# A change to a kernel

A Trainium2 kernel in Tile. Each change is traced through the code before it is run; then its result is given, and at the end why.

## The inputs

From the reference program:

~~~python
D_MODEL = 2048
BATCH = 1
SEQ = 256
DEPTH = 1
ATTN_HEADS = 8
HEAD_DIM = 128
ATTN_WIDTH = ATTN_HEADS * HEAD_DIM
CONV_WIDTH = D_MODEL // 2
CONV_K = 3
MOBA_BLOCK = 256
MOBA_TOP_K = 3
QUERY_CHUNK = 64
D_FF = 4 * D_MODEL
PLE_DIM = 256
RMS_EPS = 1e-6
IN_SIZES = (ATTN_WIDTH, ATTN_WIDTH, ATTN_WIDTH, CONV_WIDTH, CONV_WIDTH, CONV_WIDTH, D_MODEL, D_MODEL)
IN_COLS = sum(IN_SIZES)
N_MIXERS = 2
N_META = 16
CONV_WIDTH_2 = 31
HEAD_DIM_2 = 64
N_HEADS = D_MODEL // HEAD_DIM_2
N_KV_HEADS = N_HEADS // 8
GROUP = N_HEADS // N_KV_HEADS
WINDOW = 128
BLOCK = 128
N_BUCKETS = 32
MAX_DISTANCE = 128
D_FF_2 = ((8 * D_MODEL + 3 * 256 - 1) // (3 * 256)) * 256
QKV_WIDTH = (N_HEADS + 2 * N_KV_HEADS) * HEAD_DIM_2
LN_EPS = 1e-5
NEG_INF = -1e30
_drawn_inputs = setup_inputs
def setup_inputs(seed=0):
    out = dict(first_inputs(seed))
    for name, value in second_inputs(seed + 1).items():
        if name != "x":
            out[name + "_2"] = value
    return out
def setup_inputs(seed=0):
    import zlib
    import numpy as np
    out = dict(_drawn_inputs(seed))
    spreads = {}
    factors = {'g_q': 8.0,
     'g_k': 8.0,
     'g_ple': 8.0,
     'conv_b_in_2': 4.461,
     'conv_b_dw_2': 2.784,
     'conv_ln_g_2': 4.317,
     'conv_ln_b_2': 4.998,
     'conv_b_out_2': 3.063,
     'norm_mix_pre_2': 4.579,
     'norm_mix_post_2': 5.173,
     'norm_ffn_pre_2': 4.368,
     'norm_ffn_post_2': 6.367}
    for name, (base, spread) in spreads.items():
        noise = np.random.default_rng([zlib.crc32(name.encode()), seed]).standard_normal(out[name].shape)
        drawn = base * np.exp(spread * noise) if base else spread * noise
        out[name] = jnp.asarray(drawn.astype(out[name].dtype))
    for name, factor in factors.items():
        out[name] = (out[name] * factor).astype(out[name].dtype)
    return out
~~~

## The kernel

This version passes the check below.

~~~python
from contextlib import ExitStack
import numpy as np
import concourse.bass as bass
import concourse.tile as tile
from concourse import mybir
from concourse.masks import make_identity
F32 = mybir.dt.float32
F32R = mybir.dt.float32r
BF16 = mybir.dt.bfloat16
AF = mybir.ActivationFunctionType
ALU = mybir.AluOpType
AX = mybir.AxisListType
PSUM = bass.MemoryType.PSUM
P = 128
S = 256
D = 2048
KT = D // P
C = 512
NC4 = D // C
META = 16
SM = S + META
NH = 8
FF1 = 8192
FF2 = 5632
RMS_EPS = 1e-6
LN_EPS = 1e-5
TAPS = 31
PAD = TAPS - 1 - META
BIG = 3.0e38
ROWS = {}
def _rows():
    at = 0
    for name, n in (
        ("g_mix", 16), ("g_mlp", 16), ("g_ple", 16), ("g_pre", 16), ("ln_g", 16), ("ln_b", 16),
        ("g_fpre", 16), ("b_in", 32), ("b_dw", 16), ("g_q", 1), ("g_k", 1), ("w_conv", 24),
        ("w_dw", TAPS * 16),
    ):
        ROWS[name] = at
        at += n
    return at
NROWS = _rows()
NTAB = -(-NROWS // P)
W_CG_CHUNKS = [8, 9, 10, 11, 6, 7, 12, 13, 14, 15, 16, 17, 18, 19]
FF2_GROUPS = [(0, 8), (8, 8), (16, 6)]
CW = 256
POOL_TAPS, POOL_TAPS_LAST, PE_TAPS_LAST, LATE_TAPS = 4, 7, 16, 8
class Act(list):
    def __init__(self, tiles):
        super().__init__(tiles)
        self.pending = []
        self.ahead = 2
    def need(self, k):
        while self.pending and self.pending[0][0] <= k + self.ahead:
            self.pending.pop(0)[1]()
class Kernel:
    RAW, HL, LEAD = 3, 5, 3
    def __init__(self, ctx, tc, a):
        self.tc, self.nc, self.a = tc, tc.nc, a
        pool = lambda name, bufs, **kw: ctx.enter_context(tc.tile_pool(name=name, bufs=bufs, **kw))
        self.const = pool("const", 1)
        self.rawp = pool("raw", self.RAW)
        self.hlp = pool("hl", self.HL)
        self.actp = pool("act", 4)
        self.m8p = pool("m8", 4)
        self.t2p = pool("t2", 4)
        self.smp = pool("sm", 2)
        self.accp = pool("acc", 4, space=PSUM)
        self.tpp = pool("tp", 2, space=PSUM)
        self.auxp = pool("aux", 2, space=PSUM)
        self.units = []
        self.n_loaded = self.n_split = self.n_taken = 0
        self.raws, self.parts, self.halves = {}, {}, []
        self.todo = []
        self.limit = 1 << 30
        self.lead = self.LEAD
        self.pool_lo = set()
    def plan(self, ap, half_units=2, pool_lo=False):
        u = len(self.units)
        self.units.append((ap, half_units))
        for i in range(half_units):
            if pool_lo:
                self.pool_lo.add(len(self.halves))
            self.halves.append((u, i))
    def plan_pair(self, ap0, ap1, pool_lo=(False, False)):
        at = len(self.halves)
        self.plan(ap0, pool_lo=pool_lo[0])
        self.plan(ap1, pool_lo=pool_lo[1])
        h, on = self.halves[at:], [at + i in self.pool_lo for i in range(4)]
        self.halves[at:] = [h[0], h[2], h[1], h[3]]
        self.pool_lo -= set(range(at, at + 4))
        self.pool_lo |= {at + i for i, j in enumerate((0, 2, 1, 3)) if on[j]}
    def load(self):
        u = self.n_loaded
        if u >= len(self.units):
            return
        ap, n = self.units[u]
        raw = self.rawp.tile([P, 2 * 1024], F32, name=f"raw{u}", tag="raw")
        self.raws[u] = raw
        self.nc.sync.dma_start(raw[:, :n * 1024], ap)
        self.n_loaded += 1
    def split(self):
        i = self.n_split
        if i >= len(self.halves):
            return
        u, j = self.halves[i]
        while self.n_loaded <= u:
            self.load()
        raw = self.raws[u][:, j * 1024:(j + 1) * 1024]
        hi = self.hlp.tile([P, 1024], F32R, name=f"hi{i}", tag="hi")
        lo = self.hlp.tile([P, 1024], F32R, name=f"lo{i}", tag="lo")
        self.nc.scalar.activation(hi, raw, AF.Copy)
        eng = self.nc.gpsimd if i in self.pool_lo else self.nc.vector
        eng.tensor_tensor(lo, raw, hi.bitcast(F32), op=ALU.subtract)
        self.parts[i] = (hi, lo)
        self.n_split += 1
        if self.n_split < len(self.halves):
            while self.n_loaded < min(len(self.units), min(u for u, _ in self.halves[self.n_split:self.n_split + 3]) + self.RAW):
                self.load()
    def take(self):
        i = self.n_taken
        while self.n_split <= min(i + self.lead, self.limit - 1, len(self.halves) - 1):
            self.split()
        self.n_taken += 1
        due = [f for n, f in self.todo if n <= i]
        self.todo = [(n, f) for n, f in self.todo if n > i]
        for f in due:
            f()
        return self.parts.pop(i)
    def fill(self):
        while self.n_split < min(self.n_taken + self.LEAD, len(self.halves)):
            self.split()
    def later(self, n, f):
        self.todo.append((self.n_taken + n - 1, f))
    def flush(self):
        while self.todo:
            todo, self.todo = self.todo, []
            for _, f in todo:
                f()
    def small(self, tag, n=8, bufs=None):
        return self.smp.tile([P, n], F32, name=tag, tag=tag, **({"bufs": bufs} if bufs else {}))
    def t2(self, name):
        return self.t2p.tile([P, C], F32, name=name, tag="t2")
    def rows(self, name, i, n=1):
        at = ROWS[name] + i
        return self.tab[:, at:at + n]
    def sumsq(self, x, out, parts=P):
        junk = self.smp.tile([P, C], BF16, name="junk", tag="junk", bufs=1)
        self.nc.scalar.activation(junk[:parts, :x.shape[-1]], x, AF.Square, accum_out=out)
    def rstd(self, sums, out, power=-0.5, count=D, eps=RMS_EPS):
        parts, n = out.shape[0], out.shape[1]
        v = self.small("rs_v")[:parts]
        if sums.shape[-1] > n:
            self.nc.vector.reduce_sum(v[:, :n], sums, axis=AX.X)
            sums = v[:, :n]
        self.nc.vector.tensor_scalar(v[:, :n], sums, 1.0 / count, eps, op0=ALU.mult, op1=ALU.add)
        e = self.mhalf if power == -0.5 else self.mone
        self.nc.gpsimd.tensor_tensor(out, v[:, :n], e[:parts, :n], op=ALU.pow)
    def new_act(self, name, halves=2):
        return Act([self.actp.tile([P, 8, 2, SM], F32R, name=f"{name}{i}", tag="act") for i in range(halves)])
    def put(self, act, kt, off, src, n=1, scale=None, width=S):
        t = act[kt // 8]
        k = kt % 8
        hi = t[:, k:k + n, 0, off:off + width]
        lo = t[:, k:k + n, 1, off:off + width]
        if n == 1:
            hi, lo = t[:, k, 0, off:off + width], t[:, k, 1, off:off + width]
        if scale is None:
            self.nc.scalar.activation(hi, src, AF.Copy)
            self.nc.vector.tensor_tensor(lo, src, hi.bitcast(F32), op=ALU.subtract)
        else:
            self.nc.scalar.activation(hi, src, AF.Copy, scale=scale)
            self.nc.vector.scalar_tensor_tensor(lo, src, scale, hi.bitcast(F32), op0=ALU.mult, op1=ALU.subtract)
    def turn(self, srcs, act, kt0, gain, off=0):
        tps = []
        for jj in range(2):
            tp = self.tpp.tile([P, 2, S], F32, name="tp", tag="tp")
            for j in range(2):
                for h in range(2):
                    k = 2 * jj + j
                    self.nc.tensor.transpose(tp[:, j, h * P:(h + 1) * P], srcs[h][:, k * P:(k + 1) * P], self.ident)
            tps.append(tp)
        for j in range(2):
            for jj in range(2):
                k = kt0 + 2 * jj + j
                self.put(act, k, off, tps[jj][:, j, :], scale=self.rows(gain, k))
    def acc(self, name="acc"):
        return [self.accp.tile([P, C], F32, name=f"{name}{h}", tag="acc") for h in range(2)]
    def gemm(self, act, k0, nk, *outs, last=True):
        mm = self.nc.tensor.matmul
        for kk in range(0, nk, 2):
            for out in outs:
                act.need(k0 + kk)
                hi, lo = self.take()
                for j in range(2):
                    k = k0 + kk + j
                    act.need(k)
                    t, kq = act[k // 8], k % 8
                    st, en = kk + j == 0, last and kk + j == nk - 1
                    w_hi, w_lo = hi[:, j * C:(j + 1) * C], lo[:, j * C:(j + 1) * C]
                    for h in range(2):
                        s = slice(h * P, (h + 1) * P)
                        mm(out[h], t[:, kq, 0, s], w_hi, start=st, stop=False)
                        mm(out[h], t[:, kq, 0, s], w_lo, start=False, stop=False)
                        mm(out[h], t[:, kq, 1, s], w_hi, start=False, stop=en)
    def gemm_t(self, act, nk, n=1):
        mm = self.nc.tensor.matmul
        outs = [[self.accp.tile([P, 2, S], F32, name=f"acct{b}", tag="acc") for b in range(2)] for _ in range(n)]
        for kk in range(0, nk, 4):
            for out in outs:
                act.need(kk)
                hi, lo = self.take()
                for j in range(4):
                    k = kk + j
                    act.need(k)
                    x = act[k // 8][:, k % 8, :, :S]
                    for b in range(2):
                        c = slice(j * CW + b * P, j * CW + (b + 1) * P)
                        if k == 0:
                            mm(out[b], hi[:, c], x, start=True, stop=False)
                            mm(out[b][:, 0], lo[:, c], x[:, 0], start=False, stop=False)
                        else:
                            mm(out[b][:, 0], lo[:, c], x[:, 0], start=False, stop=False)
                            mm(out[b], hi[:, c], x, start=False, stop=k == nk - 1)
        ts = []
        for out in outs:
            t = self.t2("gt").rearrange("p (b s) -> p b s", b=2)
            for b in range(2):
                self.nc.scalar.activation(t[:, b], out[b][:, 1], AF.Copy)
            for b in range(2):
                self.nc.vector.tensor_tensor(t[:, b], out[b][:, 0], t[:, b], op=ALU.add)
            ts.append(t)
        return ts if n > 1 else ts[0]
    def bcast(self, rows):
        out = self.auxp.tile([P, len(rows), S], F32, name="bc", tag="aux")
        n = len(rows)
        for h in range(2):
            dg = self.smp.tile([P, 384], F32, name="dg", tag="w", bufs=5)
            for i, r in enumerate(rows):
                self.nc.vector.tensor_scalar(dg[:, i * P:(i + 1) * P], self.ident, r[:, h:h + 1], None, op0=ALU.mult)
            self.nc.tensor.matmul(out[:, :, h * P:(h + 1) * P], self.ones,
                                  dg[:, :n * P].rearrange("p (a b) -> p a b", a=n), start=True, stop=True)
        return out
    def over2(self, row):
        return row.unsqueeze(1).to_broadcast([P, 2, S])
    def setup(self):
        nc, a = self.nc, self.a
        warm = self.small("warm")
        nc.gpsimd.memset(warm, 0.0)
        nc.scalar.activation(warm, warm, AF.Copy)
        self.res = self.const.tile([P, 2, D], F32, name="res")
        x = a["x"].rearrange("(h p) d -> p h d", p=P)
        self.tab = self.const.tile([P, NTAB * P], F32, name="tab")
        raw = self.m8p.tile([P, 2064], F32, name="tab_raw", tag="m8")
        full = NROWS // P
        nc.scalar.dma_start(raw[:, :P], a["table"][:P, :])
        for n in range(NC4):
            nc.sync.dma_start(self.res[:, :, n * C:(n + 1) * C], x[:, :, n * C:(n + 1) * C])
            u, i = divmod(n, 2)
            if i == 0:
                self.raws[u] = self.rawp.tile([P, 2 * 1024], F32, name=f"raw{u}", tag="raw")
                self.n_loaded += 1
            c = slice(i * 1024, (i + 1) * 1024)
            nc.sync.dma_start(self.raws[u][:, c], self.units[u][0][:, c])
        nc.scalar.dma_start(raw[:, P:full * P].rearrange("p (i c) -> p i c", c=P),
                            a["table"][P:full * P, :].rearrange("(i p) c -> p i c", p=P))
        n = NROWS - full * P
        if n:
            nc.scalar.dma_start(raw[:n, full * P:(full + 1) * P], a["table"][full * P:, :])
        self.tab_raw = raw
        self.load()
        self.ident = self.const.tile([P, P], F32, name="ident")
        make_identity(nc, self.ident)
        self.ones = self.const.tile([P, P], F32, name="ones")
        nc.gpsimd.memset(self.ones, 1.0)
        self.mhalf = self.const.tile([P, 8], F32, name="mhalf")
        nc.gpsimd.memset(self.mhalf, -0.5)
        self.mone = self.const.tile([P, 8], F32, name="mone")
        nc.gpsimd.memset(self.mone, -1.0)
        self.mask = self.const.tile([P, P], F32, name="mask")
        nc.gpsimd.memset(self.mask, BIG)
        nc.gpsimd.affine_select(self.mask, self.mask, pattern=[[-1, P]], compare_op=ALU.is_ge, fill=-BIG, base=0,
                                channel_multiplier=1)
    def table(self, first, last):
        nc = self.nc
        tp = self.auxp.tile([P, C], F32, name="tp", tag="aux")
        for i in range(first, last):
            n = min(P, NROWS - i * P)
            nc.tensor.transpose(tp[:, (i - first) * P:(i - first) * P + n], self.tab_raw[:n, i * P:(i + 1) * P],
                                self.ident[:n, :n])
        w = min(last * P, NROWS) - first * P
        nc.vector.tensor_copy(self.tab[:, first * P:first * P + w], tp[:, :w])
    def chunk(self, t, n):
        return [t[:, h, n * C:(n + 1) * C] for h in range(2)]
    def stats(self, n, tag="stat"):
        if n == 0:
            self.stat = self.smp.tile([P, 2, NC4], F32, name=tag, tag="stat")
        for h in range(2):
            self.sumsq(self.res[:, h, n * C:(n + 1) * C], self.stat[:, h, n:n + 1])
    def row_scale(self, name, power=-0.5):
        r = self.const.tile([P, 2], F32, name=name)
        self.rstd(self.stat, r, power)
        return r
    def project_in(self):
        nc = self.nc
        xT = self.new_act("xT")
        r1 = self.const.tile([P, 2], F32, name="r1")
        self.lead = 1
        self.table(0, 1)
        self.split()
        def part(n):
            self.turn(self.chunk(self.res, n), xT, 4 * n, "g_mix")
            if n == 0:
                for i in range(1, NTAB, 4):
                    self.later(2, lambda i=i: self.table(i, min(i + 4, NTAB)))
            self.later(2, lambda: self.stats(n))
            if n == NC4 - 1:
                self.later(2, lambda: self.rstd(self.stat, r1))
                self.lead = self.LEAD
        xT.pending = [(4 * n, lambda n=n: part(n)) for n in range(NC4)]
        qk = self.actp.tile([P, 2, NH, S], F32, name="qk", tag="act")
        for i in range(4):
            ps = self.acc()
            self.gemm(xT, 0, KT, ps)
            if i == 0:
                g = self.rows("g_q", 0)
                nc.vector.tensor_scalar(g, g, float(P) ** -0.5, None, op0=ALU.mult)
            self.qk_norm(ps, r1, qk[:, i // 2], 4 * (i % 2), "g_q" if i < 2 else "g_k")
        v = self.m8p.tile([P, 2, 1024], F32, name="v", tag="m8")
        for i in range(2):
            ps = self.acc()
            self.gemm(xT, 0, KT, ps)
            for h in range(2):
                nc.scalar.activation(v[:, h, i * C:(i + 1) * C], ps[h], AF.Copy, scale=r1[:, h:h + 1])
        self.oT = self.new_act("oT", 1)
        for h in range(NH):
            self.later(1 + 3 * h, lambda h=h: self.attend(h, qk, v))
        bc = self.bcast([r1])
        r1b = self.smp.tile([P, S], F32, name="r1b", tag="bc", bufs=2)
        nc.vector.tensor_copy(r1b, bc[:, 0])
        r1s = self.smp.tile([P, S], F32, name="r1s", tag="bc", bufs=2)
        nc.vector.tensor_tensor(r1s, r1b, r1b, op=ALU.mult)
        cc = self.m8p.tile([P, 8, S], F32, name="cc", tag="m8")
        for i in range(4):
            t = self.gemm_t(xT, KT)
            nc.vector.tensor_tensor(cc[:, 2 * i:2 * i + 2], t, self.over2(r1s), op=ALU.mult)
        uT = self.m8p.tile([P, 8, S + 2], F32, name="uT", tag="m8")
        nc.gpsimd.memset(uT[:, :, 0:2], 0.0)
        cv = self.m8p.tile([P, 8, S], F32, name="cv", tag="m8")
        for i in range(4):
            t = self.gemm_t(xT, KT)
            nc.vector.tensor_tensor(uT[:, 2 * i:2 * i + 2, 2:2 + S], t, cc[:, 2 * i:2 * i + 2], op=ALU.mult)
            for k in range(3):
                for c in range(2 * i, 2 * i + 2):
                    w = self.rows("w_conv", k * 8 + c)
                    if k == 0:
                        nc.vector.tensor_scalar(cv[:, c], uT[:, c, 0:S], w, None, op0=ALU.mult)
                    else:
                        nc.vector.scalar_tensor_tensor(cv[:, c], uT[:, c, k:k + S], w, cv[:, c],
                                                       op0=ALU.mult, op1=ALU.add)
            nc.vector.tensor_tensor(cv[:, 2 * i:2 * i + 2], cv[:, 2 * i:2 * i + 2], self.over2(r1b), op=ALU.mult)
        self.yT = self.new_act("yT", 1)
        for i in range(4):
            t = self.gemm_t(xT, KT)
            nc.vector.tensor_tensor(t, t, cv[:, 2 * i:2 * i + 2], op=ALU.mult)
            self.put(self.yT, 2 * i, 0, t, n=2)
        self.sig = []
        for g in range(2):
            ts = [self.m8p.tile([P, 8, S], F32, name=f"sig{g}{h}", tag="m8") for h in range(2)]
            self.sig.append(ts)
            for i in range(8):
                t = self.gemm_t(xT, KT)
                nc.vector.tensor_tensor(t, t, self.over2(r1b), op=ALU.mult)
                j = 2 * i % 8
                nc.scalar.activation(ts[i // 4][:, j:j + 2], t, AF.Sigmoid)
    def qk_norm(self, ps, r1, dst, head0, gain):
        nc = self.nc
        fs = []
        for h in range(2):
            f = self.t2("f")
            nc.scalar.activation(f, ps[h], AF.Copy, scale=r1[:, h:h + 1])
            ss = self.small("qk_ss")
            for j in range(4):
                self.sumsq(f[:, j * P:(j + 1) * P], ss[:, j:j + 1])
            rs = self.small("qk_rs")
            self.rstd(ss[:, 0:4], rs[:, 0:4], count=P)
            nc.vector.tensor_tensor(f.rearrange("p (a b) -> p a b", a=4), f.rearrange("p (a b) -> p a b", a=4),
                                    rs[:, 0:4].unsqueeze(2).to_broadcast([P, 4, P]), op=ALU.mult)
            fs.append(f)
        def go():
            for jj in range(2):
                tp = self.tpp.tile([P, 2, S], F32, name="tp", tag="tp")
                for j in range(2):
                    for h in range(2):
                        k = 2 * jj + j
                        nc.tensor.transpose(tp[:, j, h * P:(h + 1) * P], fs[h][:, k * P:(k + 1) * P], self.ident)
                nc.scalar.activation(dst[:, head0 + 2 * jj:head0 + 2 * jj + 2, :], tp, AF.Copy, scale=self.rows(gain, 0))
        self.later(3, go)
    def attend(self, hd, qk, v):
        nc = self.nc
        q, k = qk[:, 0, hd], qk[:, 1, hd]
        sc = self.auxp.tile([P, 384], F32, name="sc", tag="aux")
        nc.tensor.matmul(sc[:, 0:128], q[:, 0:128], k[:, 0:128], start=True, stop=True)
        nc.tensor.matmul(sc[:, 128:384], q[:, 128:256], k, start=True, stop=True)
        pr = self.smp.tile([P, 384], F32, name="pr", tag="w", bufs=5)
        st = self.small("at_st")
        nc.vector.tensor_tensor(pr[:, 0:128], sc[:, 0:128], self.mask, op=ALU.min)
        nc.vector.tensor_copy(pr[:, 128:256], sc[:, 128:256])
        nc.vector.tensor_tensor(pr[:, 256:384], sc[:, 256:384], self.mask, op=ALU.min)
        for b, s in enumerate((slice(0, 128), slice(128, 384))):
            nc.vector.reduce_max(st[:, b:b + 1], pr[:, s], axis=AX.X)
        nc.vector.tensor_scalar(st[:, 2:4], st[:, 0:2], -1.0, None, op0=ALU.mult)
        for b, s in enumerate((slice(0, 128), slice(128, 384))):
            nc.scalar.activation(pr[:, s], pr[:, s], AF.Exp, bias=st[:, 2 + b:3 + b], accum_out=st[:, 4 + b:5 + b])
        nc.vector.reciprocal(st[:, 6:8], st[:, 4:6])
        for b, s in enumerate((slice(0, 128), slice(128, 384))):
            nc.vector.tensor_scalar(pr[:, s], pr[:, s], st[:, 6 + b:7 + b], None, op0=ALU.mult)
        def turn():
            tp = self.auxp.tile([P, 384], F32, name="pt", tag="aux")
            for i in range(3):
                nc.tensor.transpose(tp[:, i * P:(i + 1) * P], pr[:, i * P:(i + 1) * P], self.ident)
            pt = self.smp.tile([P, 384], F32, name="ptT", tag="w", bufs=5)
            nc.scalar.activation(pt, tp, AF.Copy)
            def out():
                o = self.auxp.tile([P, S], F32, name="o", tag="aux")
                c = slice(hd * P, (hd + 1) * P)
                nc.tensor.matmul(o, v[:, 0, c], pt[:, 0:256], start=True, stop=False)
                nc.tensor.matmul(o[:, 128:256], v[:, 1, c], pt[:, 256:384], start=False, stop=True)
                self.put(self.oT, hd, 0, o)
            self.later(1, out)
        self.later(2, turn)
    def merge(self):
        nc = self.nc
        mT = self.new_act("mT")
        for i in range(8):
            j = 2 * i % 8
            t = self.gemm_t(self.oT, 8)
            nc.vector.tensor_tensor(t, t, self.sig[0][i // 4][:, j:j + 2], op=ALU.mult)
            y = self.gemm_t(self.yT, 8)
            nc.vector.tensor_tensor(y, y, self.sig[1][i // 4][:, j:j + 2], op=ALU.mult)
            nc.vector.tensor_tensor(t, t, y, op=ALU.add)
            self.put(mT, 2 * i, 0, t, n=2)
        rT = self.new_act("rT")
        for n in range(NC4):
            ps = self.acc()
            self.gemm(mT, 0, KT, ps)
            self.residual(n, ps)
            self.later(2, lambda n=n: self.turn(self.chunk(self.res, n), rT, 4 * n, "g_mlp"))
        return rT
    def residual(self, n, ps, scale=None, stats=True):
        for h in range(2):
            r = self.res[:, h, n * C:(n + 1) * C]
            if scale is None:
                self.nc.vector.tensor_tensor(r, ps[h], r, op=ALU.add)
            else:
                self.nc.vector.scalar_tensor_tensor(r, ps[h], scale[:, h:h + 1], r, op0=ALU.mult, op1=ALU.add)
        if stats:
            self.stats(n)
    def mlp(self, rT):
        nc = self.nc
        r2 = self.row_scale("r2", -1.0)
        groups = FF1 // D
        for g in range(groups):
            fT = self.new_act("fT")
            for i in range(8):
                t = self.gemm_t(rT, KT)
                nc.vector.scalar_tensor_tensor(t, t, 0.0, t, op0=ALU.max, op1=ALU.mult)
                self.put(fT, 2 * i, 0, t, n=2)
            if g == groups - 1:
                pT = self.new_act("pT")
            for n in range(NC4):
                ps = self.acc()
                self.gemm(fT, 0, KT, ps)
                self.residual(n, ps, r2, stats=g == groups - 1)
                if g == groups - 1:
                    self.later(2, lambda n=n: self.turn(self.chunk(self.res, n), pT, 4 * n, "g_ple"))
        return pT
    def embed(self, pT):
        nc = self.nc
        r3 = self.row_scale("r3")
        pe = self.pe
        for n in range(NC4):
            ps = self.acc()
            self.gemm(pT, 0, KT, ps)
            sg = []
            for h in range(2):
                t = self.t2("sg")
                nc.scalar.activation(t, ps[h], AF.Sigmoid, scale=r3[:, h:h + 1])
                sg.append(t)
            ps = self.acc()
            self.gemm(pe, 0, 2, ps)
            for h in range(2):
                nc.vector.tensor_tensor(sg[h], ps[h], sg[h], op=ALU.mult)
                r = self.res[:, h, n * C:(n + 1) * C]
                nc.vector.tensor_tensor(r, r, sg[h], op=ALU.add)
            self.stats(n)
        r4 = self.row_scale("r4")
        hT = self.new_act("hT")
        for q in range(2):
            self.put(hT, 8 * q, 0, self.meta[:, 8 * q * META:8 * (q + 1) * META], n=8, width=META)
        def part(n):
            hs = []
            for h in range(2):
                t = self.t2("hn")
                nc.vector.tensor_scalar(t, self.res[:, h, n * C:(n + 1) * C], r4[:, h:h + 1], None, op0=ALU.mult)
                hs.append(t)
            self.turn(hs, hT, 4 * n, "g_pre", off=META)
        hT.pending = [(4 * n, lambda n=n: part(n)) for n in range(NC4)]
        return hT
    def load_ple(self):
        nc = self.nc
        raw = self.m8p.tile([P, 2, 256], F32, name="p_raw", tag="m8")
        nc.gpsimd.dma_start(raw, self.a["p"].rearrange("(h p) d -> p h d", p=P))
        self.pe = Act([self.m8p.tile([P, 2, 2, S], F32R, name="pe", tag="m8")])
        def go():
            tp = self.tpp.tile([P, 2, S], F32, name="tp", tag="tp")
            for j in range(2):
                for h in range(2):
                    nc.tensor.transpose(tp[:, j, h * P:(h + 1) * P], raw[:, h, j * P:(j + 1) * P], self.ident)
            self.put(self.pe, 0, 0, tp, n=2)
        self.later(8, go)
    def load_meta(self):
        nc = self.nc
        raw = self.m8p.tile([P, 2064], F32, name="meta_raw", tag="m8")
        m = raw[:META, :D]
        nc.gpsimd.dma_start(m, self.a["meta"])
        self.meta = self.const.tile([P, KT * META], F32, name="meta")
        def go():
            st = self.small("meta_st")
            for n in range(NC4):
                self.sumsq(m[:, n * C:(n + 1) * C], st[:META, n:n + 1], META)
            r = self.small("meta_r")
            self.rstd(st[:META, 0:4], r[:META, 0:1])
            nc.vector.tensor_scalar(m, m, r[:META, 0:1], None, op0=ALU.mult)
            def turn():
                tp = self.tpp.tile([P, KT, META], F32, name="tp", tag="tp")
                for k in range(KT):
                    nc.tensor.transpose(tp[:, k, :], m[:, k * P:(k + 1) * P], self.ident[:META, :META])
                g = self.rows("g_pre", 0, KT).unsqueeze(2).to_broadcast([P, KT, META])
                nc.vector.tensor_tensor(self.meta.rearrange("p (k m) -> p k m", k=KT), tp, g, op=ALU.mult)
            self.later(3, turn)
        self.later(8, go)
    def conv_block(self, hT):
        nc = self.nc
        mm = nc.tensor.matmul
        vs = [self.m8p.tile([P, 8, S], F32, name=f"vs{h}", tag="m8") for h in range(2)]
        self.vs = vs
        self.bo = self.broadcast_row("b_out")
        self.gp = self.broadcast_row("g_post")
        self.bst = [self.const.tile([P, 8, 6], F32, name=f"bst{h}") for h in range(2)]
        diag = self.actp.tile([P, PE_TAPS_LAST, P], F32, name="diag", tag="act")
        for blks in [(b,) for b in range(KT)]:
            pas = [[self.accp.tile([P, C], F32, name="pa", tag="acc")[:, :SM] for _ in range(2)] for _ in blks]
            if blks[0] == KT - 1:
                self.limit = self.n_taken + 4
            for k0 in range(0, KT, 4):
                for pa in pas:
                    hT.need(k0)
                    hi, lo = self.take()
                    for j in range(4):
                        k = k0 + j
                        hT.need(k)
                        t, kq = hT[k // 8], k % 8
                        for g in range(2):
                            c = slice(j * CW + g * P, j * CW + (g + 1) * P)
                            mm(pa[g], hi[:, c], t[:, kq, 0, :], start=k == 0, stop=False)
                            mm(pa[g], hi[:, c], t[:, kq, 1, :], start=False, stop=False)
                            mm(pa[g], lo[:, c], t[:, kq, 0, :], start=False, stop=k == KT - 1)
                i = 4 * (blks[0] - 2) + k0 // 4
                if 0 <= i < PE_TAPS_LAST:
                    nc.scalar.activation(diag[:, i], self.ident, AF.Copy,
                                         scale=self.rows("w_dw", (TAPS - 1 - i) * 16 + KT - 1))
            for blk, pa in zip(blks, pas):
                self.taps(blk, pa, diag)
        self.limit = 1 << 30
        self.late()
        self.flush()
        return self.layer_norm()
    def taps(self, blk, pa, diag):
        nc = self.nc
        last = blk == KT - 1
        sg = self.t2("sg")[:, :SM]
        nc.scalar.activation(sg, pa[1], AF.Sigmoid, bias=self.rows("b_in", 16 + blk))
        u = self.smp.tile([P, 384], F32, name="u31", tag="w", bufs=5)
        nc.vector.memset(u[:, :PAD], 0.0)
        nc.vector.scalar_tensor_tensor(u[:, PAD:PAD + SM], pa[0], self.rows("b_in", blk), sg, op0=ALU.add, op1=ALU.mult)
        if blk < KT - 1:
            self.split()
        if blk:
            self.late()
        out = self.vs[blk // 8][:, blk % 8]
        w = lambda t: self.rows("w_dw", t * 16 + blk)
        x = lambda t: u[:, t:t + S]
        n_pool = POOL_TAPS_LAST if last else POOL_TAPS
        end = TAPS - (PE_TAPS_LAST if last else 0)
        two, prod = self.t2("two"), self.t2("prod")
        nc.scalar.activation(two[:, :S], x(0), AF.Identity, scale=w(0), bias=self.rows("b_dw", blk))
        nc.scalar.activation(two[:, S:], x(1), AF.Copy, scale=w(1))
        if last:
            ps = self.tpp.tile([P, S], F32, name="pt", tag="tp")
            for t in range(end, TAPS):
                nc.tensor.matmul(ps, diag[:, TAPS - 1 - t], x(t), start=t == end, stop=t == TAPS - 1)
        c = [prod[:, :S], prod[:, S:]]
        for n in range(n_pool):
            if n > 1:
                c.append(self.smp.tile([P, 384], F32, name="prod", tag="w", bufs=5)[:, :S])
            nc.scalar.activation(c[n], x(2 + n), AF.Copy, scale=w(2 + n))
            if last and n:
                nc.gpsimd.tensor_tensor(c[0], c[0], c[n], op=ALU.add)
        if not last:
            def sums():
                for n in range(1, n_pool):
                    nc.gpsimd.tensor_tensor(c[0], c[0], c[n], op=ALU.add)
            self.later(1, sums)
        cs = [self.auxp.tile([P, S], F32, name=f"cs{i}", tag="aux") for i in range(2)]
        acc = [two[:, :S], two[:, S:]]
        def run(t0, t1):
            for t in range(t0, t1):
                o = out if t == end - 1 else cs[t % 2]
                nc.vector.scalar_tensor_tensor(o, x(t), w(t), acc[t % 2], op0=ALU.mult, op1=ALU.add)
                acc[t % 2] = o
        def rest():
            run(mid, end)
            nc.vector.tensor_tensor(out, acc[end % 2], out, op=ALU.add)
            nc.vector.tensor_tensor(out, out, c[0], op=ALU.add)
            if last:
                nc.vector.tensor_tensor(out, ps, out, op=ALU.add)
        mid = end if last else end - LATE_TAPS
        run(2 + n_pool, mid)
        self.late = rest
        if blk % 2 == 0:
            return
        def go():
            tp = self.tpp.tile([P, 2, 2, P], F32, name="tp", tag="tp")
            for j in range(2):
                v = self.vs[blk // 8][:, blk % 8 - 1 + j]
                for h in range(2):
                    nc.tensor.transpose(tp[:, h, j], v[:, h * P:(h + 1) * P], self.ident)
            for h in range(2):
                nc.vector.bn_stats(self.bst[h][:, blk // 2], tp[:, h].rearrange("p a b -> p (a b)"))
        self.later(7, go)
    def layer_norm(self):
        nc = self.nc
        mv = self.const.tile([P, 2, 2], F32, name="mv")
        lr = self.const.tile([P, 2], F32, name="lr")
        for h in range(2):
            nc.vector.bn_aggr(mv[:, h, :], self.bst[h])
        bm = self.bcast([mv[:, :, 0]])
        self.rstd(mv[:, :, 1], lr, count=1, eps=LN_EPS)
        self.fill()
        br = self.bcast([lr])
        sT = self.new_act("sT")
        made = {}
        pair = lambda k: self.vs[k // 8][:, k % 8:k % 8 + 2]
        def center(k, op, by):
            if k < KT:
                nc.vector.tensor_tensor(pair(k), pair(k), self.over2(by[:, 0]), op=op)
        def gate(k):
            if k < KT:
                v = pair(k)
                sg = made[k] = self.t2("sg").rearrange("p (a b) -> p a b", a=2)
                for j in range(2):
                    g, b = self.rows("ln_g", k + j), self.rows("ln_b", k + j)
                    nc.scalar.activation(sg[:, j], v[:, j], AF.Sigmoid, scale=g, bias=b)
                    nc.vector.tensor_scalar(v[:, j], v[:, j], g, b, op0=ALU.mult, op1=ALU.add)
                center(k + 2, ALU.mult, br)
                nc.vector.tensor_tensor(sg, v, sg, op=ALU.mult)
        def part(k):
            self.put(sT, k, 0, made[k], n=2)
            gate(k + 2)
            center(k + 6, ALU.subtract, bm)
        for k in (0, 2, 4):
            center(k, ALU.subtract, bm)
        center(0, ALU.mult, br)
        gate(0)
        sT.ahead = 1
        sT.pending = [(k, lambda k=k: part(k)) for k in range(0, KT, 2)]
        return sT
    def broadcast_row(self, name):
        t = self.m8p.tile([P, 2064], F32, name=name, tag="m8")
        self.nc.gpsimd.dma_start(t[:, :D], self.a[name].to_broadcast([P, D]))
        return t
    def conv_out(self, sT):
        nc = self.nc
        bo, gp = self.bo, self.gp
        us = [self.m8p.tile([P, 2064], F32, name=f"u2{h}", tag="m8") for h in range(2)]
        st = self.smp.tile([P, 2, NC4], F32, name="stat", tag="stat")
        def gain(n):
            s = slice(n * C, (n + 1) * C)
            for h in range(2):
                nc.gpsimd.tensor_tensor(us[h][:, s], us[h][:, s], gp[:, s], op=ALU.mult)
        for ns in ((0, 1), (2,), (3,)):
            pss = [self.acc() for _ in ns]
            self.gemm(sT, 0, KT, *pss)
            for n, ps in zip(ns, pss):
                s = slice(n * C, (n + 1) * C)
                for h in range(2):
                    nc.vector.tensor_tensor(us[h][:, s], ps[h], bo[:, s], op=ALU.add)
                    self.sumsq(us[h][:, s], st[:, h, n:n + 1])
                if n < NC4 - 1:
                    gain(n)
        self.stat = st
        r5 = self.row_scale("r5")
        gain(NC4 - 1)
        gT = self.new_act("gT")
        def add(n):
            if n < NC4:
                s = slice(n * C, (n + 1) * C)
                for h in range(2):
                    r = self.res[:, h, s]
                    nc.vector.scalar_tensor_tensor(r, us[h][:, s], r5[:, h:h + 1], r, op0=ALU.mult, op1=ALU.add)
        def part(n):
            add(n + 1)
            self.turn(self.chunk(self.res, n), gT, 4 * n, "g_fpre")
            self.later(1, lambda: self.stats(n))
            if n == NC4 - 1:
                self.later(1, lambda: self.rstd(self.stat, self.r6))
                self.later(3, lambda: nc.vector.tensor_copy(self.r6b, self.bcast([self.r6])[:, 0]))
        self.r6 = self.const.tile([P, 2], F32, name="r6")
        self.r6b = self.smp.tile([P, S], F32, name="r6b", tag="bc", bufs=2)
        add(0)
        gT.pending = [(4 * n, lambda n=n: part(n)) for n in range(NC4)]
        return gT
    def swiglu(self, gT):
        nc = self.nc
        r6b = self.r6b
        ys = [self.m8p.tile([P, 2064], F32, name=f"ys{h}", tag="m8") for h in range(2)]
        gf = self.broadcast_row("g_fpost")
        st = self.smp.tile([P, 2, NC4], F32, name="stat", tag="stat")
        for gi, (c0, nch) in enumerate(FF2_GROUPS):
            fT = self.new_act("fT")
            for n in range(nch):
                if gi == n == 0:
                    z, u = self.gemm_t(gT, KT, 2)
                else:
                    z, u = self.gemm_t(gT, KT), None
                nc.vector.tensor_tensor(z, z, self.over2(r6b), op=ALU.mult)
                sg = self.t2("sg").rearrange("p (a b) -> p a b", a=2)
                nc.scalar.activation(sg, z, AF.Sigmoid)
                nc.vector.tensor_tensor(z, z, sg, op=ALU.mult)
                u = u or self.gemm_t(gT, KT)
                nc.vector.tensor_tensor(u, u, self.over2(r6b), op=ALU.mult)
                nc.vector.tensor_tensor(u, u, z, op=ALU.mult)
                self.put(fT, 2 * n, 0, u, n=2)
            end = gi == len(FF2_GROUPS) - 1
            for n in range(NC4):
                if end and n == NC4 - 1:
                    break
                s = slice(n * C, (n + 1) * C)
                ps = self.acc()
                self.gemm(fT, 0, 2 * nch, ps)
                for h in range(2):
                    if gi == 0:
                        nc.scalar.activation(ys[h][:, s], ps[h], AF.Copy)
                    else:
                        nc.vector.tensor_tensor(ys[h][:, s], ps[h], ys[h][:, s], op=ALU.add)
                    if end:
                        self.sumsq(ys[h][:, s], st[:, h, n:n + 1])
                        nc.gpsimd.tensor_tensor(ys[h][:, s], ys[h][:, s], gf[:, s], op=ALU.mult)
        self.stat = st
        self.finish(fT, 2 * nch, ys, gf, st)
    def finish(self, fT, nk, ys, gf, st):
        nc = self.nc
        n = NC4 - 1
        s = slice(n * C, (n + 1) * C)
        ps = self.acc()
        split = max(0, nk - 2 * self.HL)
        self.gemm(fT, 0, split, ps, last=False)
        parts = {k: self.take() for k in range(split, nk, 2)}
        r7 = self.const.tile([P, 2], F32, name="r7")
        for h in range(2):
            for k in range(split, nk):
                hi, lo = parts[k - k % 2]
                t, kq, c = fT[k // 8], k % 8, slice(k % 2 * C, (k % 2 + 1) * C)
                x = t[:, kq, :, h * P:(h + 1) * P]
                nc.tensor.matmul(ps[h], x[:, 0], hi[:, c], start=k == 0, stop=False)
                nc.tensor.matmul(ps[h], x[:, 0], lo[:, c], start=False, stop=False)
                nc.tensor.matmul(ps[h], x[:, 1], hi[:, c], start=False, stop=k == nk - 1)
            y, yg = ys[h][:, s], self.t2("yg")
            nc.vector.tensor_tensor(y, ps[h], y, op=ALU.add)
            self.sumsq(y, st[:, h, n:n + 1])
            nc.vector.tensor_tensor(yg, y, gf[:, s], op=ALU.mult)
            self.rstd(st[:, h:h + 1], r7[:, h:h + 1])
            out = self.a["out"][h * P:(h + 1) * P, :]
            for i in range(NC4):
                q = slice(i * C, (i + 1) * C)
                r, y = self.res[:, h, q], ys[h][:, q] if i < NC4 - 1 else yg
                if i < NC4 - 1:
                    nc.vector.scalar_tensor_tensor(r, y, r7[:, h:h + 1], r, op0=ALU.mult, op1=ALU.add)
                else:
                    nc.scalar.activation(y, y, AF.Copy, scale=r7[:, h:h + 1])
                    nc.gpsimd.tensor_tensor(r, y, r, op=ALU.add)
                nc.sync.dma_start(out[:, q], r)
    def schedule_stream(self):
        a = self.a
        for n in range(6):
            for k in range(4):
                self.plan(a["w_qkv"][n, k])
        for n in range(28):
            for k in range(2):
                self.plan(a["w_cg"][n, k])
        for n in range(8):
            self.plan(a["w_attn_out"][n, 0])
            self.plan(a["w_conv_out"][n, 0])
        for n in range(NC4):
            for k in range(4):
                self.plan(a["w_o"][n, k])
        for g in range(FF1 // D):
            for n in range(8):
                for k in range(2):
                    self.plan(a["w_up"][8 * g + n, k])
            for n in range(NC4):
                for k in range(4):
                    self.plan(a["w_down"][n, 4 * g + k])
        for n in range(NC4):
            for k in range(4):
                self.plan(a["w_gate"][n, k])
            self.plan(a["w_proj"][n, 0], 1)
        for n in range(KT):
            for k in range(2):
                self.plan(a["c_in"][n, k], pool_lo=True)
        for k in range(4):
            self.plan_pair(a["c_out"][0, k], a["c_out"][1, k], (True, k == 0))
        for n in range(2, NC4):
            for k in range(4):
                self.plan(a["c_out"][n, k])
        for c0, nch in FF2_GROUPS:
            for n in range(c0, c0 + nch):
                if n == 0:
                    for k in range(2):
                        self.plan_pair(a["f_gate"][0, k], a["f_up"][0, k])
                    continue
                for w in ("f_gate", "f_up"):
                    for k in range(2):
                        self.plan(a[w][n, k])
            for n in range(NC4):
                for k in range(c0 // 2, (c0 + nch) // 2):
                    self.plan(a["f_down"][n, k])
    def build(self):
        self.schedule_stream()
        self.setup()
        self.project_in()
        rT = self.merge()
        self.load_ple()
        self.load_meta()
        pT = self.mlp(rT)
        hT = self.embed(pT)
        sT = self.conv_block(hT)
        gT = self.conv_out(sT)
        self.swiglu(gT)
def _blocks(w, rows=4, width=C):
    k, n = w.shape
    t = w.reshape(k // (P * rows), rows, P, n // width, width).transpose(3, 0, 2, 1, 4)
    return np.ascontiguousarray(t).reshape(n // width, k // (P * rows), P, rows * width)
def _layout(i):
    f = lambda name: np.asarray(i[name])
    out = {"x": f("x")[0], "p": f("p")[0, 0], "meta": f("meta_tokens_2")}
    w_in = f("w_in")[0].reshape(D, 20, C)
    out["w_qkv"] = _blocks(w_in[:, :6].reshape(D, -1))
    out["w_cg"] = _blocks(w_in[:, W_CG_CHUNKS].reshape(D, -1), 8, CW)
    for to, of, rows, width in (
        ("w_attn_out", "w_attn_out", 8, CW), ("w_conv_out", "w_conv_out", 8, CW), ("w_o", "w_o", 4, C),
        ("w_up", "w_up", 8, CW), ("w_down", "w_down", 4, C), ("w_gate", "w_ple_gate", 4, C),
        ("w_proj", "w_ple_proj", 2, C), ("c_out", "conv_w_out_2", 4, C), ("f_gate", "ffn_w_gate_2", 8, CW),
        ("f_up", "ffn_w_up_2", 8, CW), ("f_down", "ffn_w_down_2", 4, C),
    ):
        out[to] = _blocks(f(of)[0], rows, width)
    ci = f("conv_w_in_2")[0].reshape(D, 2, KT, P).transpose(0, 2, 1, 3).reshape(D, 2 * D)
    out["c_in"] = _blocks(ci, 8, CW)
    table = [f(n).reshape(-1, P) for n in (
        "g_mix", "g_mlp", "g_ple", "norm_mix_pre_2", "conv_ln_g_2", "conv_ln_b_2", "norm_ffn_pre_2", "conv_b_in_2",
        "conv_b_dw_2", "g_q", "g_k", "w_conv", "conv_w_dw_2")]
    out["table"] = np.concatenate(table)
    out["b_out"] = f("conv_b_out_2").reshape(1, D)
    out["g_post"] = f("norm_mix_post_2").reshape(1, D)
    out["g_fpost"] = f("norm_ffn_post_2").reshape(1, D)
    return {k: np.ascontiguousarray(v) for k, v in out.items()}
def kernel(**inputs):
    import concourse.bacc as bacc
    from concourse.bass_utils import run_bass_kernel_spmd
    nc = bacc.Bacc("TRN2", target_bir_lowering=False, num_devices=1)
    arrays = _layout(inputs)
    aps = {
        n: nc.dram_tensor(f"in_{n}", v.shape, mybir.dt.from_np(v.dtype), kind="ExternalInput").ap()
        for n, v in arrays.items()
    }
    aps["out"] = nc.dram_tensor("out", (S, D), F32, kind="ExternalOutput").ap()
    with tile.TileContext(nc) as tc, ExitStack() as ctx, tc.manual_schedule():
        Kernel(ctx, tc, aps).build()
    r = run_bass_kernel_spmd(nc, [{f"in_{n}": v for n, v in arrays.items()}], core_ids=[0])
    return r.results[0]["out"].reshape(1, S, D)
~~~

## The check

Each version is built for the chip and then run in the instruction-level simulator with its race detector on. The run must end, and the outputs must be finite and agree with the reference within bounds. A version can fail by a data race, a semaphore race, a deadlock, NaN or inf, wrong values, a read of memory that it has not written, or a refusal by the build. The simulator fills memory that was never written with NaN and refuses most reads of bytes that still belong to an earlier tile. Tile gives a tile its slot at its first write; tiles of one tag take their slots in the order in which the code first writes them, while other ready work may be reordered; a deadlock over slots is found when the kernel is built.

## Change 1, to the kernel above

~~~diff
--- before.py
+++ after.py
@@ -230,6 +230,10 @@
                 self.nc.vector.tensor_tensor(t[:, b], out[b][:, 0], t[:, b], op=ALU.add)
             ts.append(t)
         return ts if n > 1 else ts[0]
+    def warm(self, n):
+        t = self.auxp.tile([P, P], F32, name="warm", tag="aux")
+        for _ in range(n):
+            self.nc.tensor.matmul(t, self.ident, self.ident, start=True, stop=True)
     def bcast(self, rows):
         out = self.auxp.tile([P, len(rows), S], F32, name="bc", tag="aux")
         n = len(rows)
@@ -305,6 +309,7 @@
         xT = self.new_act("xT")
         r1 = self.const.tile([P, 2], F32, name="r1")
         self.lead = 1
+        self.warm(6)
         self.table(0, 1)
         self.split()
         def part(n):
@@ -493,6 +498,7 @@
                 r = self.res[:, h, n * C:(n + 1) * C]
                 nc.vector.tensor_tensor(r, r, sg[h], op=ALU.add)
             self.stats(n)
+        self.warm(12)
         r4 = self.row_scale("r4")
         hT = self.new_act("hT")
         for q in range(2):
@@ -658,18 +664,20 @@
             if k < KT:
                 v = pair(k)
                 sg = made[k] = self.t2("sg").rearrange("p (a b) -> p a b", a=2)
+                z = self.t2("z").rearrange("p (a b) -> p a b", a=2)
                 for j in range(2):
                     g, b = self.rows("ln_g", k + j), self.rows("ln_b", k + j)
                     nc.scalar.activation(sg[:, j], v[:, j], AF.Sigmoid, scale=g, bias=b)
-                    nc.vector.tensor_scalar(v[:, j], v[:, j], g, b, op0=ALU.mult, op1=ALU.add)
+                    nc.vector.tensor_scalar(z[:, j], v[:, j], g, b, op0=ALU.mult, op1=ALU.add)
                 center(k + 2, ALU.mult, br)
-                nc.vector.tensor_tensor(sg, v, sg, op=ALU.mult)
+                nc.vector.tensor_tensor(sg, z, sg, op=ALU.mult)
         def part(k):
             self.put(sT, k, 0, made[k], n=2)
             gate(k + 2)
-            center(k + 6, ALU.subtract, bm)
-        for k in (0, 2, 4):
-            center(k, ALU.subtract, bm)
+            center(k + 4, ALU.subtract, bm)
+        center(0, ALU.subtract, bm)
+        center(2, ALU.subtract, bm)
+        self.warm(12)
         center(0, ALU.mult, br)
         gate(0)
         sT.ahead = 1
@@ -699,6 +707,7 @@
                 if n < NC4 - 1:
                     gain(n)
         self.stat = st
+        self.warm(8)
         r5 = self.row_scale("r5")
         gain(NC4 - 1)
         gT = self.new_act("gT")
@@ -767,6 +776,9 @@
         self.gemm(fT, 0, split, ps, last=False)
         parts = {k: self.take() for k in range(split, nk, 2)}
         r7 = self.const.tile([P, 2], F32, name="r7")
+        base = self.small("r7b")
+        nc.vector.reduce_sum(base[:, :2], st[:, :, :n], axis=AX.X)
+        nc.vector.tensor_scalar(base[:, :2], base[:, :2], 1.0 / D, RMS_EPS, op0=ALU.mult, op1=ALU.add)
         for h in range(2):
             for k in range(split, nk):
                 hi, lo = parts[k - k % 2]
@@ -779,17 +791,14 @@
             nc.vector.tensor_tensor(y, ps[h], y, op=ALU.add)
             self.sumsq(y, st[:, h, n:n + 1])
             nc.vector.tensor_tensor(yg, y, gf[:, s], op=ALU.mult)
-            self.rstd(st[:, h:h + 1], r7[:, h:h + 1])
+            v = self.small("r7v")[:, h:h + 1]
+            nc.vector.tensor_scalar(v, st[:, h, n:n + 1], 1.0 / D, base[:, h:h + 1], op0=ALU.mult, op1=ALU.add)
+            nc.gpsimd.tensor_tensor(r7[:, h:h + 1], v, self.mhalf[:, h:h + 1], op=ALU.pow)
             out = self.a["out"][h * P:(h + 1) * P, :]
-            for i in range(NC4):
-                q = slice(i * C, (i + 1) * C)
-                r, y = self.res[:, h, q], ys[h][:, q] if i < NC4 - 1 else yg
-                if i < NC4 - 1:
-                    nc.vector.scalar_tensor_tensor(r, y, r7[:, h:h + 1], r, op0=ALU.mult, op1=ALU.add)
-                else:
-                    nc.scalar.activation(y, y, AF.Copy, scale=r7[:, h:h + 1])
-                    nc.gpsimd.tensor_tensor(r, y, r, op=ALU.add)
-                nc.sync.dma_start(out[:, q], r)
+            for c0, c1 in ((0, 256), (256, 512), (512, 1024), (1024, 1536), (1536, 2048)):
+                r, y = self.res[:, h, c0:c1], ys[h][:, c0:c1] if c1 < D else yg
+                nc.vector.scalar_tensor_tensor(r, y, r7[:, h:h + 1], r, op0=ALU.mult, op1=ALU.add)
+                nc.sync.dma_start(out[:, c0:c1], r)
     def schedule_stream(self):
         a = self.a
         for n in range(6):
~~~

### Trace

1. The hunks in order:
   - New `warm(n)`: one `[P, P]` F32 tile in `auxp`, tag `aux`, written by n fp32 matmuls of `ident` and never read.
   - `project_in`: `warm(6)` before `table(0, 1)`.
   - `embed`: `warm(12)` before `r4`.
   - `layer_norm`, `gate`: a second t2 tile `z` takes the affine result.
   - `layer_norm`, centering: `center(k + 6, ...)` becomes `center(k + 4, ...)`, the early subtraction of pair 4 goes, and `warm(12)` comes before `center(0, ALU.mult, br)`.
   - `conv_out`: `warm(8)` before `r5`.
   - `finish`: new small tiles `r7b` and `r7v`, a split rstd, five output slices, and all final adds on VectorE.

2. `warm` operands. `ident` is SBUF fp32 `[128,128]`, built by `make_identity` in `setup`, before `project_in`. The output is 512 bytes per partition in one PSUM bank. Each matmul has `start=True`, and the Trainium skill (PSUM page) says that PSUM writes from matmuls land in issue order. Nothing reads the result. The method name does not clash with the local variable `warm` in `setup`. The operands are legal.

3. PSUM capacity: acc 4, tp 2 and aux 2 make 8 banks, all used as before. `warm` adds no bank but competes for the two aux slots, so each call site needs a count of live aux tiles.

4. `project_in`: no aux tile exists before `warm(6)`. It takes the first slot and `table(0, 1)` the second. The next table tile waits only for the last warm matmul, already issued. No difficulty here. `embed`: `attend` and its callbacks ended long before, and `embed` uses acc, so `warm(12)` finds a slot.

5. `layer_norm`: which aux tiles are live? Before it, `self.late()` ends the reads of `cs0` and `cs1`. Then `bm = self.bcast([mv[:, :, 0]])` takes one slot and `br = self.bcast([lr])` the other. `bcast` returns the PSUM tile itself, and `center` reads `by[:, 0]` from it. Both slots are therefore held until the last `center`.

6. Where is that last read? `part(10)` runs `gate(12)`, which runs `center(14, ALU.mult, br)`, then `center(14, ALU.subtract, bm)`. `part(12)` asks for pair 16, stopped by `if k < KT`. Both final reads are in `part(10)`, which sits in `sT.pending` and is invoked by `act.need` in the `conv_out` gemm. The new `self.warm(12)` is written before all of that. Its first matmul needs a third aux slot, while neither older tile can be released.

7. Can the readers in `part(10)` finish without PE? With `ahead = 1`, `part(10)` is called at the first `need(k)` with k + 1 >= 10, which is k = 9.
   - The first gemm has two outs. At kk = 8, out 0, take index 8 has been made before `need(9)`.
   - With `lead = 3`, take 8 forces splits through relative index 11. That is twelve hi/lo pairs against `HL = 5` slots per tag.
   - The later pairs need slots freed by gemm matmuls reading the earlier pairs.
   - Those hi copies are on ScalarE and the lo subtractions on GpSimd or VectorE, written ahead of the ScalarE and VectorE work of `part(10)`.
   - In written order the gemm matmuls stand behind the warm matmul on PE.

8. The ring is: warm on PE waits for the aux slot of `bm` or `br`; its release waits for `part(10)` on VectorE; ScalarE and VectorE ahead of that point wait for hl slots; those wait for gemm matmuls on PE; and those stand behind warm. ScalarE and VectorE are strict FIFO by the Trainium skill (TensorE page), whose PE reorder window lifts only LDWEIGHTS and not matmuls.

9. Could the builder place gemm matmuls ahead of warm? Ready work may be reordered in general, and the gemm does not depend on the warm tile. However, the kernel is built under `tc.manual_schedule()`, and its `later`, `lead` and `pending` machinery arranges the written order by hand. The body of `manual_schedule` is not printed. If it keeps written order, the ring is closed; if it lets gemm pass, it opens.

10. t2 count: `gate(0)` takes sg0 and z0, `gate(2)` takes sg2 and z2, filling four slots. `part(0)` reads sg0 before `gate(2)`, and z0's last read is inside `gate(0)`. At `gate(4)`, sg4 and z4 reuse slots whose readers are already written. This rotation holds.

11. Order of centering. The early calls subtract pairs 0 and 2. `gate(0)` scales pair 2 after its subtraction, correctly. `part(0)` runs `gate(2)`, whose `center(4, ALU.mult, br)` comes before `center(4, ALU.subtract, bm)`. Pair 4 becomes v*r - m instead of (v - m)*r. `part(2)` does the same to pair 6, and `part(10)` to pair 14. Six of eight pairs are off by m(r - 1), finite but wrong. The old code had pair 4 subtracted up front and k + 6 in `part`, always one pair ahead of the scaling.

12. `conv_out` `warm(8)`: after all gemms, `bm` and `br` have had their last reads, so a slot is available.

13. `finish`: `reduce_sum` over `st[:, :, :3]` gives `[P, 2]`, and columns 0 to 2 were written by `sumsq` in `swiglu`. `base[:, h:h + 1]` is a legal fp32 pointer scalar. `v` = last/D + base equals the old total. `mhalf` has 8 columns. The slices tile 0..2048, and `yg` matches the last 512 columns.

14. SBUF in bytes: const about 22752, raw 24576, hl 40960, act 69632, m8 33024, t2 8192, sm about 11264. The sum is about 210400 against about 212,800 usable. The new small tags add 128, so space holds.

15. Weighing. Two faults stand in `layer_norm`. The aux ring is met at build, before any value is computed, provided written order is kept. The swapped centering is certain whenever the program runs and gives wrong values. The manual schedule makes the ring the likelier first failure, with wrong values as the alternative. The forecast is a deadlock over the aux slots.

Verdict before the run: it deadlocks (chance of passing: 3 in 100).

### Result

The version deadlocked.

~~~text
DeadlockException: Deadlock detected!
Tile warm_14556 (needed by I-14557, InstMatmult from kernel.py::236) is waiting for a slot of tag 'aux' of pool 'aux' (bufs=2); all of that tag's slots are held by bc_14521, bc_14545.
Tile hi585_14641 (needed by I-14643, InstActivation from kernel.py::111) is waiting for a slot of tag 'hi' of pool 'hl' (bufs=5); all of that tag's slots are held by hi580_14531, hi581_14535, hi582_14539, hi583_14596, hi584_14625.
Tile raw297_14672 (needed by I-14673, InstDMACopy from kernel.py::99) is waiting for a slot of tag 'raw' of pool 'raw' (bufs=3); all of that tag's slots are held by raw294_14296, raw295_14543, raw296_14600.
If the tiles on a line above must be live at the same time, raise bufs= for their tag or give some of them another tag.
  line 896, in kernel: with tile.TileContext(nc) as tc, ExitStack() as ctx, tc.manual_schedule():
~~~

## Trying a fix

Steps 6 to 8 found the ring: `warm_14556` needs a slot of `aux` (bufs=2), held by `bc_14521` and `bc_14545`, the tiles `bm` and `br`; the `hi585_14641` and `raw297_14672` lines follow from it. A repair needs a slot that no later callback holds, such as `tp`. Step 11's swapped centering needs mending too.

~~~diff
--- before.py
+++ after.py
@@ -232,5 +232,5 @@
         return ts if n > 1 else ts[0]
     def warm(self, n):
-        t = self.auxp.tile([P, P], F32, name="warm", tag="aux")
+        t = self.tpp.tile([P, P], F32, name="warm", tag="tp")
         for _ in range(n):
             self.nc.tensor.matmul(t, self.ident, self.ident, start=True, stop=True)
@@ -674,6 +674,6 @@
         def part(k):
             self.put(sT, k, 0, made[k], n=2)
+            center(k + 4, ALU.subtract, bm)
             gate(k + 2)
-            center(k + 4, ALU.subtract, bm)
         center(0, ALU.subtract, bm)
         center(2, ALU.subtract, bm)
~~~

At all four warm calls every earlier `tp` tile already has its last reader written, including the last block's `ps`, read in `late`. The two slots therefore free without later work, and PSUM stays at 8 banks. Subtracting pair k + 4 before `gate(k + 2)` restores (v - m)*r for pairs 4 to 14. The remaining risk lies in `finish`, whose mixed immediate and pointer scalars and new slices were not reached at run time; they appear sound by count. Chance of passing: 88 in 100.

The patched version passed the check.

The pass confirms that warm tiles under `tp` leave the build free of the deadlock, and that the outputs agree once the two centering lines are swapped; it was not run on a chip. Neither hunk was tested alone. The patch cures the fault and keeps all four warm calls, but they now share two slots with the transposes. Calling `self.warm(12)` in `layer_norm` before `br = self.bcast([lr])` would, by the slot count, be another repair with the `aux` tag kept; it was not run.

## Why change 1 failed

A tile asked for in a full tag gets a slot only if every use of an older tile can finish without work that must itself wait for the new tile, directly or behind the new tile's first write in an engine's queue. Work written later on another engine may still go ahead if it does not depend on that queue. That the gemm matmuls stay behind `warm` on PE is inferred from the code and the message, since the body of `manual_schedule` is not printed. Before the change, no `aux` tile was written between `br` and the last `center`.

The second rule is one of order: each pair must have its mean subtracted before it is scaled. The older code kept this by subtracting pairs 0, 2 and 4 up front and asking for k + 6 in `part`.

On a chip. The build stops while the instructions are being ordered, so no program exists and nothing reaches a chip.

The trace in hindsight. Steps 5 to 8 decided it and hold. Step 9 rested on the unprinted body of `manual_schedule`; the result shows that the builder did not place enough gemm matmuls ahead of warm to open the ring. Step 11 also recounts correctly. The build stopped before any value existed, so the wrong order of centering was not run, and the patched version does not have it.

To carry over. When a change adds a tile to a tag, list the tiles of that tag live at each call site, including those read by deferred callbacks. Check whether any of their remaining uses depends, directly or through other slots and queues, on work that must wait for the new tile or stands behind its first write on the same engine.
